# Reworked start-up (first modulation chunk, row norms, first projection unit), lagged modulation steps, deferred gate product and wider column products

A Trainium2 kernel in Tile, reviewed for correctness before it was run.

## The reference

~~~python
import jax, jax.numpy as jnp
from jax import lax
import numpy as np
D_MODEL = 2048
BATCH = 1
SEQ = 256
DEPTH = 1
D_MIX = D_MODEL
CONV_W = D_MIX // 2
CONV_GROUPS = 16
GLA_HEADS = 4
GLA_DV = D_MIX - CONV_W
HEAD_V = GLA_DV // GLA_HEADS
GLA_DK = GLA_DV // 2
HEAD_K = GLA_DK // GLA_HEADS
GATE_RANK = 16
GATE_TAU = 16
CHUNK = 64
CONV_K = 3
D_FF = 5632
EPS = 1e-6
D_IN = 3 * CONV_W + 2 * GLA_DK + 2 * GLA_DV + GATE_RANK
kernel_name = "hybrid_conv_gla_convffn_adaln"
def rmsnorm(x, w):
    x32 = x.astype(jnp.float32)
    y = x32 * lax.rsqrt(jnp.mean(x32 * x32, axis=-1, keepdims=True) + EPS)
    return (y * w.astype(jnp.float32)).astype(x.dtype)
def causal_dwconv3(u, w):
    s = u.shape[1]
    up = jnp.pad(u, ((0, 0), (CONV_K - 1, 0), (0, 0)))
    return up[:, :s] * w[0] + up[:, 1:s + 1] * w[1] + up[:, 2:] * w[2]
def gla_chunked(q, k, v, log_a):
    bsz, s, h, dk = q.shape
    dv = v.shape[-1]
    nc = s // CHUNK
    def to_chunks(t):
        return t.reshape(bsz, nc, CHUNK, h, t.shape[-1]).transpose(1, 0, 3, 2, 4).astype(jnp.float32)
    mask = jnp.tril(jnp.ones((CHUNK, CHUNK), dtype=bool))[None, None, :, :, None]
    def step(state, inp):
        qc, kc, vc, gc = inp
        b = jnp.cumsum(gc, axis=2)
        diff = b[:, :, :, None, :] - b[:, :, None, :, :]
        decay = jnp.exp(jnp.where(mask, diff, -jnp.inf))
        scores = jnp.einsum('bhid,bhjd,bhijd->bhij', qc, kc, decay)
        o = jnp.einsum('bhij,bhje->bhie', scores, vc) + jnp.einsum('bhid,bhde->bhie', qc * jnp.exp(b), state)
        b_last = b[:, :, -1:, :]
        state = jnp.exp(b_last[:, :, 0, :])[..., None] * state + jnp.einsum(
            'bhjd,bhje->bhde', kc * jnp.exp(b_last - b), vc)
        return state, o
    state0 = jnp.zeros((bsz, h, dk, dv), jnp.float32)
    _, o = lax.scan(step, state0, (to_chunks(q), to_chunks(k), to_chunks(v), to_chunks(log_a)))
    return o.transpose(1, 0, 3, 2, 4).reshape(bsz, s, h, dv)
def hybrid_mixer(h, w_in, conv_w, gate_w2, gate_b, gla_norm_w, w_out):
    bsz, s, _ = h.shape
    proj = h @ w_in
    splits = np.cumsum([CONV_W, CONV_W, CONV_W, GLA_DK, GLA_DK, GLA_DV, GLA_DV])
    cb, cc, cx, q, k, v, r, a_lr = jnp.split(proj, splits, axis=-1)
    y_conv = cb * causal_dwconv3(cc * cx, conv_w)
    log_a = jax.nn.log_sigmoid((a_lr @ gate_w2 + gate_b).astype(jnp.float32)) / GATE_TAU
    q = q.reshape(bsz, s, GLA_HEADS, HEAD_K) * (HEAD_K ** -0.5)
    k = k.reshape(bsz, s, GLA_HEADS, HEAD_K)
    v = v.reshape(bsz, s, GLA_HEADS, HEAD_V)
    log_a = log_a.reshape(bsz, s, GLA_HEADS, HEAD_K)
    o = gla_chunked(q, k, v, log_a).astype(h.dtype)
    o = rmsnorm(o, gla_norm_w) * jax.nn.silu(r.reshape(bsz, s, GLA_HEADS, HEAD_V))
    y_gla = o.reshape(bsz, s, GLA_DV)
    return jnp.concatenate([y_conv, y_gla], axis=-1) @ w_out
def conv_ffn(h, w_up, ffn_conv_w, w_down):
    u = causal_dwconv3(h @ w_up, ffn_conv_w)
    g, val = jnp.split(u, 2, axis=-1)
    return (jax.nn.silu(g) * val) @ w_down
def setup_inputs(seed: int = 0) -> dict:
    key = jax.random.key(seed)
    ks = jax.random.split(key, 20)
    n = jax.random.normal
    f = jnp.float32
    L = DEPTH
    return {
        "x": n(ks[0], (BATCH, SEQ, D_MODEL), f),
        "c": n(ks[1], (BATCH, D_MODEL), f),
        "w_mod": n(ks[2], (L, D_MODEL, 6 * D_MODEL), f) * (0.5 * D_MODEL ** -0.5),
        "b_mod": 0.01 * n(ks[3], (L, 6 * D_MODEL), f),
        "mix_pre_w": 1.0 + 0.05 * n(ks[4], (L, D_MODEL), f),
        "mix_post_w": 1.0 + 0.05 * n(ks[5], (L, D_MODEL), f),
        "w_in": n(ks[6], (L, D_MODEL, D_IN), f) * D_MODEL ** -0.5,
        "conv_w": n(ks[7], (L, CONV_K, CONV_W), f) * CONV_K ** -0.5,
        "gate_w2": n(ks[8], (L, GATE_RANK, GLA_DK), f) * GATE_RANK ** -0.5,
        "gate_b": 0.01 * n(ks[9], (L, GLA_DK), f),
        "gla_norm_w": 1.0 + 0.05 * n(ks[10], (L, HEAD_V), f),
        "w_out": n(ks[11], (L, D_MIX, D_MODEL), f) * D_MIX ** -0.5,
        "ffn_pre_w": 1.0 + 0.05 * n(ks[12], (L, D_MODEL), f),
        "ffn_post_w": 1.0 + 0.05 * n(ks[13], (L, D_MODEL), f),
        "w_up": n(ks[14], (L, D_MODEL, 2 * D_FF), f) * D_MODEL ** -0.5,
        "ffn_conv_w": n(ks[15], (L, CONV_K, 2 * D_FF), f) * CONV_K ** -0.5,
        "w_down": n(ks[16], (L, D_FF, D_MODEL), f) * D_FF ** -0.5,
    }
def reference(x, c, w_mod, b_mod, mix_pre_w, mix_post_w, w_in, conv_w, gate_w2, gate_b, gla_norm_w,
              w_out, ffn_pre_w, ffn_post_w, w_up, ffn_conv_w, w_down):
    c_act = jax.nn.silu(c)
    for l in range(DEPTH):
        mod = (c_act @ w_mod[l] + b_mod[l])[:, None, :]
        sh_m, sc_m, g_m, sh_f, sc_f, g_f = jnp.split(mod, 6, axis=-1)
        h = rmsnorm(x, mix_pre_w[l]) * (1 + sc_m) + sh_m
        y = hybrid_mixer(h, w_in[l], conv_w[l], gate_w2[l], gate_b[l], gla_norm_w[l], w_out[l])
        x = x + g_m * rmsnorm(y, mix_post_w[l])
        h = rmsnorm(x, ffn_pre_w[l]) * (1 + sc_f) + sh_f
        y = conv_ffn(h, w_up[l], ffn_conv_w[l], w_down[l])
        x = x + g_f * rmsnorm(y, ffn_post_w[l])
    return x
_drawn_inputs = setup_inputs
def setup_inputs(seed=0):
    import zlib
    import numpy as np
    out = dict(_drawn_inputs(seed))
    spreads = {}
    factors = {'b_mod': 3.431,
     'mix_post_w': 3.486,
     'gate_b': 8.0,
     'gla_norm_w': 7.809,
     'ffn_pre_w': 2.985,
     'ffn_post_w': 3.92}
    for name, (base, spread) in spreads.items():
        noise = np.random.default_rng([zlib.crc32(name.encode()), seed]).standard_normal(out[name].shape)
        drawn = base * np.exp(spread * noise) if base else spread * noise
        out[name] = __import__('jax').numpy.asarray(drawn.astype(out[name].dtype))
    for name, factor in factors.items():
        out[name] = (out[name] * factor).astype(out[name].dtype)
    return out
~~~

## The kernel before

This version passed the check below.

Parts that the change does not touch are left out, as marked.

~~~python
from contextlib import ExitStack
import concourse.bass as bass
from concourse import mybir
from concourse._compat import with_exitstack
F32 = mybir.dt.float32
F32R = mybir.dt.float32r
BF16 = mybir.dt.bfloat16
U8 = mybir.dt.uint8
AF = mybir.ActivationFunctionType
ALU = mybir.AluOpType
AX = mybir.AxisListType
P = 128
D = 2048
T = 256
KT = D // P
DFF = 5632
EPS = 1e-6
NMIX = 48
HEADS = 4
TAU = 16.0
QS = 128.0 ** -0.5
CHUNKS = (2, 4, 5, 5)
PLAIN = ()
NMASK = 6
XRE = 5
NA = 10
G0 = 3
SQ = 1
LEAD = 2
S0 = 61
R0 = 1
ORD = (5, 0, 11, 16, 1, 12, 6, 17, 2, 13, 7, 18, 3, 14, 8, 19, 4, 15, 9, 20, 10, 21)
NBIG = 20
XLD = (0, 8)
NLD = (3, 14)
GATE = (18, 19, 20, 21)
SILU = (17, 18)
CONV = (9, 12, 13, 15)
MODS = (10, 21, 31, 44, 68)
F2_AT = (68, 73, 16)
FULL = (5, 9, 13)
FULL1 = ()
FULL2 = ()
NRAW = 6
NHI = 3
NLO = 3
NHF = 3
class Unit:
    def __init__(self, prep, low, mm, fin=()):
        self.prep, self.low, self.mm, self.fin = prep, low, mm, fin
        self.early, self.pre, self.mid, self.late = [], [], [], []
        self.hold = 0
def spread(steps, units):
    places = [p for u in units for p in (u.early, u.mid)]
    for i, f in enumerate(steps):
        places[i * len(places) // len(steps)].append(f)
def drive(units):
    due = {}
    n = len(units)
    units[0].prep()
    units[0].low()
    units[1].prep()
    for i, u in enumerate(units):
        for f in u.early:
            f()
        if not u.hold:
            if i + 2 < n:
                units[i + 2].prep()
            if i + 1 < n:
                units[i + 1].low()
        elif u.hold == 3:
            units[i + 1].low()
        for f in u.pre:
            f()
        u.mm()
        for f in u.mid:
            f()
        if u.hold in (1, 2):
            units[i + 2].prep()
        for f in due.pop(i, ()):
            f()
        for f in u.late:
            f()
        for lag, f in enumerate(u.fin):
            due.setdefault(i + 1 + lag, []).append(f)
    for i in sorted(due):
        for f in due[i]:
            f()
@with_exitstack
def layer_kernel(ctx: ExitStack, tc, x, c, w_mod, b_mod, mix_pre_w, mix_post_w, w_in, conv_w, gate_w2, gate_b,
# ... lines 91 to 94 left out
    const = ctx.enter_context(tc.tile_pool(name="const", bufs=1))
    small = ctx.enter_context(tc.tile_pool(name="small", bufs=1))
    big = ctx.enter_context(tc.tile_pool(name="big", bufs=NBIG))
    wts = ctx.enter_context(tc.tile_pool(name="wts", bufs=2))
    dram = ctx.enter_context(tc.tile_pool(name="dram", bufs=1, space=bass.MemoryType.DRAM))
    psp = ctx.enter_context(tc.tile_pool(name="psp", bufs=8, space=bass.MemoryType.PSUM))
    uid = [0]
    def nm(s):
        uid[0] += 1
        return f"{s}_{uid[0]}"
    def slot(shape, dt=F32):
        return big.tile(shape, dt, tag="big", name=nm("big"))
    def bank(shape):
        return psp.tile(shape, F32, tag="ps", name=nm("ps"))
    def col(n, name, dt=F32):
        return const.tile([P, n], dt, tag=name, name=name)
    def raw_tile(shape):
        return wts.tile(shape, F32, tag="raw", name=nm("raw"), bufs=NRAW)
    def stt(o, a, s, b, op0=ALU.mult, op1=ALU.add):
        nc.vector.scalar_tensor_tensor(o, a, s, b, op0=op0, op1=op1)
    def high(raw, shape):
        hi = wts.tile(shape, F32R, tag="wh", name=nm("wh"), bufs=NHI)
        nc.scalar.copy(hi, raw)
        return hi
    def low(raw, hi, shape):
        lo = wts.tile(shape, F32R, tag="wl", name=nm("wl"), bufs=NLO)
        nc.vector.tensor_sub(lo, raw, hi.bitcast(F32))
        return lo
    c_sb = col(KT, "c_sb")
    nc.scalar.dma_start(c_sb, c.rearrange("b (p j) -> p (b j)", j=KT))
    c_act = col(KT, "c_act")
    nc.scalar.activation(c_act, c_sb, AF.Silu)
    w_mod_v = w_mod.rearrange("(p j) (s n) -> p j s n", j=KT, s=6)
    b_mod_v = b_mod.rearrange("l (s n) -> l s n", s=6)
    def mod_steps(s0, n, a, w, nj, first=False):
        accs, cur = [], {}
        def step(j):
            if j == 0:
                acc = cur["acc"] = (slot([P, n, w]) if n * w <= 1024 else
                                    wts.tile([P, n, w], F32, tag="macc", name=nm("macc"), bufs=2))
                accs.extend(acc[:, s, :] for s in range(n))
                if first:
                    cur["b"] = slot([1, n, w])
                    nc.gpsimd.dma_start(cur["b"], b_mod_v[:, s0:s0 + n, a:a + w])
                else:
                    nc.gpsimd.memset(acc, 0.0)
                    nc.gpsimd.dma_start(acc[0:1, :, :], b_mod_v[:, s0:s0 + n, a:a + w])
            m = nj if j < KT - nj or nj < 4 else 2
            if j % m == 0:
                cur["r"] = raw_tile([P, m, n, w])
                if m == 1:
                    nc.sync.dma_start(cur["r"][:, 0, :, :], w_mod_v[:, j, s0:s0 + n, a:a + w])
                else:
                    for s in range(n):
                        nc.sync.dma_start(cur["r"][:, :, s, :], w_mod_v[:, j:j + m, s0 + s, a:a + w])
            src, cj = cur["r"][:, j % m, :, :], c_act[:, j:j + 1]
            if first and j == 0:
                nc.vector.tensor_scalar_mul(cur["acc"], src, cj)
            else:
                stt(cur["acc"], src, cj, cur["acc"])
            if first and j == 3:
                nc.vector.tensor_add(cur["acc"][0:1], cur["acc"][0:1], cur["b"])
        return accs, [lambda j=j: step(j) for j in range(KT)]
    accs0, steps0 = mod_steps(0, 2, 0, CHUNKS[0] * P, 4 if CHUNKS[0] < 3 else 2, True)
    ident = col(P, "ident")
    nc.scalar.dma_start(ident, ident_in)
    ones = col(P, "ones")
    nc.gpsimd.memset(ones, 1.0)
    ones_r = col(P, "ones_r", F32R)
    nc.scalar.copy(ones_r, ones)
    eps_t = col(1, "eps_t")
    nc.gpsimd.memset(eps_t, EPS)
    xs = [[None, None], [None, None]]
    NSV = 58
    sv_r = const.tile([NSV, P], F32, tag="sv_r", name="sv_r")
    sv = col(NSV, "sv")
    def small_columns():
        ps = bank([P, NSV])
        nc.tensor.transpose(ps, sv_r, ident[:NSV, :NSV])
        nc.vector.tensor_copy(sv, ps)
    pre_c, fpre_c = sv[:, 0:16], sv[:, 16:32]
    def conv_c(k, o):
        return sv[:, 32 + k * 8 + o:33 + k * 8 + o]
    fcw = const.tile([P, 3, 88], F32, tag="fcw", name="fcw")
    def load_fcw():
        fr = slot([88, 3, P])
        nc.gpsimd.dma_start(fr, ffn_conv_w.rearrange("l k (o p) -> (l o) k p", p=P))
        ps = bank([P, 3, 88])
        for k in range(3):
            nc.tensor.transpose(ps[:, k, :], fr[:, k, :], ident[:88, :88])
        nc.scalar.copy(fcw, ps)
    gla = {}
    alr_w = const.tile([P, KT, 16], F32, tag="alr_w", name="alr_w")
    def load_small():
        nc.gpsimd.dma_start(sv_r[0:16, :], mix_pre_w.rearrange("l (o p) -> (l o) p", p=P))
        nc.gpsimd.dma_start(sv_r[16:32, :], ffn_pre_w.rearrange("l (o p) -> (l o) p", p=P))
        nc.gpsimd.dma_start(sv_r[32:56, :], conv_w.rearrange("l k (o p) -> (l k o) p", p=P))
        nc.gpsimd.dma_start(sv_r[56:58, :], gla_norm_w.rearrange("l (o p) -> (l o) p", p=P))
    def load_gate():
# ... lines 194 to 196 left out
    def load_x(t):
        for h in range(2):
            xs[t][h] = slot([P, 1024])
            nc.sync.dma_start(xs[t][h], x[t * P:(t + 1) * P, h * 1024:(h + 1) * 1024])
    masks = const.tile([P, NMASK, P], U8, tag="masks", name="masks")
    def load_masks():
        masks_f = slot([P, NMASK, P])
        nc.gpsimd.dma_start(masks_f, masks_in)
        nc.gpsimd.tensor_copy(masks, masks_f)
    reset = col(T, "reset")
    nc.gpsimd.memset(reset, 1.0)
    for i in range(4):
        nc.gpsimd.memset(reset[:, i * 64:i * 64 + 1], 0.0)
    def split_acc(accs):
        n = len(accs)
        hi = wts.tile([P, n, 2048 // n], F32R, tag="wh", name=nm("wh"), bufs=NHI)
        lo = wts.tile([P, n, 2048 // n], F32R, tag="wl", name=nm("wl"), bufs=NLO)
        for s in range(n):
            nc.scalar.copy(hi[:, s, :], accs[s])
        for s in range(n):
            nc.vector.tensor_sub(lo[:, s, :], accs[s], hi[:, s, :].bitcast(F32))
            accs.append((hi[:, s, :], lo[:, s, :]))
    def mod_columns(accs, n, pre, tagname):
        ash = const.tile([P, 2 * n], F32, tag=tagname, name=nm("ash"))
        st = {}
        def products(tiles=None):
            r = ones if len(accs) == 2 else ones_r
            if "ps" not in st:
                st["ps"] = bank([P, 2 * n, 2])
            for o in (range(2 * n) if tiles is None else tiles):
                cs = slice((o % n) * P, (o % n + 1) * P)
                terms = (accs[o // n],) if len(accs) == 2 else accs[2 + o // n]
                for j, t in enumerate(terms):
                    nc.tensor.matmul(st["ps"][:, o, :], t[:, cs], r[:, 0:2], start=j == 0, stop=j == len(terms) - 1)
        def columns():
            nc.vector.tensor_copy(ash[:, :n], st["ps"][:, :n, 0])
            stt(ash[:, n:], st["ps"][:, n:, 0], 1.0, pre, ALU.add, ALU.mult)
        return ash, products, columns
    def mod_rows(accs, post, tiles):
        parts = []
        def load():
            parts.extend(tiles())
            for h, g in enumerate(parts):
                nc.gpsimd.dma_start(g, post[:, h * 1024:(h + 1) * 1024].rearrange("a n -> (a n)")
                                    .partition_broadcast(P))
        def half(h):
            terms, r = (accs[1], ones_r) if len(accs) == 2 else ((accs[0],), ones)
            for q in range(2):
                s, cs = slice(q * 512, (q + 1) * 512), slice(h * 1024 + q * 512, h * 1024 + (q + 1) * 512)
                ps = bank([P, 512])
                for j, term in enumerate(terms):
                    nc.tensor.matmul(ps, r, term[:, cs], start=j == 0, stop=j == len(terms) - 1)
                nc.vector.tensor_mul(parts[h][:, s], ps, parts[h][:, s])
            gpw[h] = parts[h]
        return load, half
    def std_of(ss, n, name):
        s1 = small.tile([P, 1], F32, tag=name + "s", name=nm(name))
        nc.vector.tensor_reduce(s1, ss[:, :n], AX.X, ALU.add)
        r = small.tile([P, 1], F32, tag=name + "r", name=nm(name))
        nc.scalar.activation(r, s1, AF.Sqrt, bias=eps_t, scale=1.0 / D)
        return r
    def part_of(ss, n, name):
        b = small.tile([P, 1], F32, tag=name + "b", name=nm(name))
# ... lines 260 to 265 left out
    def root_of(ss, n, b, name):
        r = small.tile([P, 1], F32, tag=name + "r", name=nm(name))
        nc.scalar.activation(r, ss[:, n - 1:n], AF.Sqrt, bias=b, scale=1.0 / D)
        return r
    def rstd_of(ss, n, name):
        r = std_of(ss, n, name)
        nc.vector.reciprocal(r, r)
        return r
    def warm_sqrt():
        w = small.tile([P, 1], F32, tag="warm", name=nm("warm"))
        nc.scalar.activation(w, eps_t, AF.Sqrt)
    def square_sum(src, dst):
        jk = wts.tile([P, 512], BF16, tag="junk", name=nm("junk"), bufs=1)
        nc.scalar.activation(jk[:, :src.shape[-1]], src, AF.Square, accum_out=dst)
    def norm_squares(t, name):
        ss = small.tile([P, 4], F32, tag=name + "ss", name=nm(name))
        for h in range(4):
            square_sum(xs[t][h // 2][:, (h % 2) * 512:(h % 2 + 1) * 512], ss[:, h:h + 1])
        return ss
    def turn_norm(src, kts, ps=None, ts=(0, 1)):
        ps = ps or bank([P, 2, T])
        for i, k in enumerate(kts):
            for t in ts:
                nc.tensor.transpose(ps[:, i, t * P:(t + 1) * P], src[t][k // 8][:, (k % 8) * P:(k % 8 + 1) * P], ident)
        return ps
    def modulate(ps, kts, ash, n, base, hf):
        for i, k in enumerate(kts):
            b = k - base
            nc.scalar.activation(hf[:, i, :], ps[:, i, :], AF.Identity,
                                 bias=ash[:, b:b + 1], scale=ash[:, n + b:n + b + 1])
    def act_high(kts, hf, hts):
        j, i0, m = kts[0] // 2, kts[0] % 2, len(kts)
        if j not in hts:
# ... lines 299 to 301 left out
        return d, src
    def act_low(d, src):
        nc.vector.tensor_sub(d[:, :, 1, :], src, d[:, :, 0, :].bitcast(F32))
    def hf_tile():
        return wts.tile([P, 2, T], F32, tag="hf", name=nm("hf"), bufs=NHF)
    def pairs(a, b):
        res = []
        while a < b:
# ... lines 310 to 312 left out
        return res
    bounds = [0]
    for n in CHUNKS:
        bounds.append(bounds[-1] + n)
    names = ("cb0", "cb1", "cc0", "cc1", "cx0", "cx1", "q", "k", "v0", "v1", "r0", "r1")
    proj = {}
    alr = const.tile([17, T], F32, tag="alr", name="alr")
    nc.gpsimd.memset(alr, 1.0)
    hts, h32 = {}, {}
    hf0 = slot([P, CHUNKS[0], T])
    written, left = set(), {}
    def evac(ci, pair, ps):
        name = names[pair // 2]
        if name not in proj:
            proj[name] = slot([P, 4, T])
        dst = proj[name][:, (pair % 2) * 2:(pair % 2) * 2 + 2, :]
        if pair not in written:
            written.add(pair)
            nc.scalar.activation(dst, ps, AF.Copy, scale=QS if name == "q" else 1.0)
        elif name == "q":
            stt(dst, ps, QS, dst)
        else:
            nc.vector.tensor_add(dst, dst, ps)
    def modulate_chunk(ci, ash, early=None):
        k0, k1 = bounds[ci], bounds[ci + 1]
        kept = []
        def first():
            for kts in pairs(k0, k1):
                ps = early.pop(0) if early else turn_norm(xs, kts)
                hf = hf0[:, kts[0]:kts[-1] + 1, :] if ci == 0 else hf_tile()
                modulate(ps, kts, ash, CHUNKS[ci], k0, hf)
                for i, k in enumerate(kts):
                    h32.setdefault(ci, {})[k] = hf[:, i, :]
                kept.append((kts, hf, act_high(kts, hf, hts)))
        def second():
            ps = bank([P, T])
            for kts, hf, parts in kept:
                for i, k in enumerate(kts):
                    nc.tensor.matmul(ps[:16, :], alr_w[:, k, :], hf[:, i, :], start=(k == k0), stop=(k == k1 - 1))
                if parts:
                    act_low(*parts)
            kept.append(ps)
        def third():
            ps = kept.pop()
            if ci == 0:
                nc.vector.tensor_copy(alr[:16, :], ps[:16, :])
            else:
                nc.vector.tensor_add(alr[:16, :], alr[:16, :], ps[:16, :])
        return first, second, third
    def in_units(ci):
        k0, n = bounds[ci], CHUNKS[ci]
        if ci == 0:
            groups = [tuple(range(g, g + 4)) for g in list(range(0, 24, 4)) + list(range(44, 20, -4))]
        elif ci == 1:
            groups = [tuple(range(g, g + 4)) for g in list(range(24, 48, 4)) + list(range(0, 24, 4))]
        elif ci == 2:
            groups = [tuple(range(g, g + 3)) for g in list(range(21, -1, -3)) + list(range(45, 23, -3))]
        else:
            groups = [tuple(range(g, g + 3)) for g in (24, 27, 30, 33)] + [(36, 37), (38, 39)]
            for o, m in ((0, 3), (3, 3), (6, 2)):
                groups += [tuple(range(g + o, g + o + m)) for g in (8, 16, 0)]
            groups += [(40, 41, 42), (43, 44, 45), (46, 47)]
        keep = ((12, 13, 14, 15), (8, 9, 10, 11), (12, 13, 14), ())[ci]
        banks, done, begun, more = {}, {}, {}, {}
        def unit(tiles, plain):
            m = len(tiles)
            cur = {}
            def prep():
                r = raw_tile([P, n, m * P])
                nc.sync.dma_start(r, w_in[k0 * P:(k0 + n) * P, tiles[0] * P:(tiles[-1] + 1) * P]
                                  .rearrange("(k p) n -> p k n", p=P))
                cur["w"] = (r,) if plain else (high(r, [P, n, m * P]),)
                cur["r"] = r
            def lows():
                if not plain:
                    cur["w"] += (low(cur["r"], cur["w"][0], [P, n, m * P]),)
            def mm():
                w = cur["w"]
                for o, nt in enumerate(tiles):
                    if nt // 2 not in banks:
                        more[nt // 2] = nt // 2 in left
                        banks[nt // 2] = left.pop(nt // 2) if more[nt // 2] else bank([P, 2, T])
                    ps = banks[nt // 2][:, nt % 2, :]
                    cs = slice(o * P, (o + 1) * P)
                    for kk in range(n):
                        k = k0 + kk
                        st = kk == 0 and not begun.get(nt // 2) and not more[nt // 2]
                        sp = kk == n - 1 and begun.get(nt // 2) == 1 and nt // 2 not in keep
                        if plain:
                            nc.tensor.matmul(ps, w[0][:, kk, cs], h32[ci][k], start=st, stop=sp)
                        else:
                            ht = hts[k // 2]
                            nc.tensor.matmul(ps, w[0][:, kk, cs], ht[:, k % 2, 0, :], start=st, stop=False)
                            nc.tensor.matmul(ps, w[0][:, kk, cs], ht[:, k % 2, 1, :], start=False, stop=False)
                            nc.tensor.matmul(ps, w[1][:, kk, cs], ht[:, k % 2, 0, :], start=False, stop=sp)
                    begun[nt // 2] = begun.get(nt // 2, 0) + 1
                    if begun[nt // 2] == 2 and nt // 2 in keep:
                        left[nt // 2] = banks[nt // 2]
            def fin():
                for p in dict.fromkeys(nt // 2 for nt in tiles):
                    done[p] = done.get(p, 0) + sum(nt // 2 == p for nt in tiles)
                    if done[p] == 2 and p not in keep:
                        evac(ci, p, banks[p])
            return Unit(prep, lows, mm, [fin])
        return [unit(g, i in (PLAIN, FULL1, FULL2, FULL)[ci]) for i, g in enumerate(groups)]
    mts = {}
    def conv_pair(i):
        s = slice((i % 2) * 2, (i % 2) * 2 + 2)
        def first():
            cb, cc, cx = (proj[n + str(i // 2)][:, s, :] for n in ("cb", "cc", "cx"))
            nc.vector.tensor_mul(cc, cc, cx)
            for j in range(2):
                nc.scalar.activation(cx[:, j, :], cc[:, j, :], AF.Copy, scale=conv_c(2, 2 * i + j))
        def second():
            cb, cc, cx = (proj[n + str(i // 2)][:, s, :] for n in ("cb", "cc", "cx"))
            for tap, d in ((1, 1), (0, 2)):
                for j in range(2):
                    stt(cx[:, j, d:], cc[:, j, :T - d], conv_c(tap, 2 * i + j), cx[:, j, d:])
            nc.vector.tensor_mul(cb, cb, cx)
            mts[i] = slot([P, 2, 2, T], F32R)
            nc.scalar.copy(mts[i][:, :, 0, :], cb)
        def third():
            cb = proj["cb" + str(i // 2)][:, s, :]
            nc.vector.tensor_sub(mts[i][:, :, 1, :], cb, mts[i][:, :, 0, :].bitcast(F32))
        return first, second, third
    flat = lambda a: a.rearrange("p h t -> p (h t)")
    halves = lambda a, w: flat(a).rearrange("p (n a w) -> p n a w", a=2, w=w)
    def gla_gate0():
        b = gla["b"] = slot([P, HEADS, T])
        gla["qk"] = [slot([P, HEADS, T]) for _ in range(2)]
        pss = []
        for hh in range(2):
# ... lines 445 to 487 left out
    def gla_level(lv):
# ... lines 489 to 510 left out
        def decay():
# ... lines 512 to 523 left out
            else:
                nc.scalar.activation(kq[:, :, 0:128], kq[:, :, 0:128], AF.Exp, scale=-1.0 / TAU)
                nc.scalar.activation(kq[:, :, 128:192], b[:, :, 128:192], AF.Exp, scale=1.0 / TAU)
                nc.scalar.activation(kq[:, :, 192:256], kq[:, :, 192:256], AF.Exp, scale=1.0 / TAU)
        def mult():
            b, kq, q, k = tensors()
            for a, i in ((k, 0), (q, 1)):
# ... lines 531 to 533 left out
                nc.vector.tensor_mul(d, d, halves(a, w)[:, :, i, :])
        def products():
            b, kq, q, k = tensors()
            if lv == -1:
# ... lines 538 to 554 left out
    def gla_out():
        st = {}
        def outputs():
            v, s = gla["v"], gla["s"]
            st["ss"] = small.tile([P, 2 * HEADS], F32, tag="gss", name="gss")
# ... lines 560 to 572 left out
        def norms():
# ... lines 574 to 577 left out
            rs = small.tile([P, 2 * HEADS], F32, tag="grs", name="grs")
# ... lines 579 to 607 left out
    ssy = [small.tile([P, 4], F32, tag=f"ssy{t}", name=f"ssy{t}") for t in range(2)]
# ... lines 609 to 612 left out
    def z_value(t, n, ps):
# ... lines 614 to 616 left out
        nc.vector.tensor_mul(zs[t][n // 2][:, cs], ps, gpw[n // 2][:, cs])
    def dense(ps, a, i, t, w, kk, ns, st, sp):
        ts_ = slice(t * P, (t + 1) * P)
        nc.tensor.matmul(ps, a[:, i, 0, ts_], w[0][:, kk, ns], start=st, stop=False)
        nc.tensor.matmul(ps, a[:, i, 0, ts_], w[1][:, kk, ns], start=False, stop=False)
        nc.tensor.matmul(ps, a[:, i, 1, ts_], w[0][:, kk, ns], start=False, stop=sp)
    def out_units(nh):
        pss, ws = {}, {}
        def block(k, t, n):
            dense(pss[t, n], mts[k // 2], k % 2, t, ws[k // 2], k % 2, slice(n * 512, (n + 1) * 512), k == 0, k == 15)
        def unit(k2):
            cur = {}
            def prep():
                r = raw_tile([P, 2, 1024])
                nc.sync.dma_start(r, w_out[k2 * 256:(k2 + 1) * 256, nh * 1024:(nh + 1) * 1024]
# ... lines 632 to 661 left out
    def ffn_stages(og, mode, pss):
# ... lines 663 to 669 left out
        def summed(dst):
            for o in range(4):
                nc.scalar.copy(dst[:, o, :], pss[o][:, 1, :])
            for o in range(4):
                nc.vector.tensor_add(dst[:, o, :], dst[:, o, :], pss[o][:, 0, :])
        def first():
            if mode == "part":
                part[og] = slot([P, 4, T])
# ... lines 678 to 693 left out
            if mode == "all":
                taps(0)
        def second():
            if mode == "rest":
                taps(0)
            taps(2)
        def third():
            if val:
                nc.vector.tensor_mul(gs[gi], gs[gi], st["c"])
# ... lines 703 to 708 left out
    def up_units(og, ks, mode):
        c0 = og * 512 if og < 11 else DFF + (og - 11) * 512
        pss = []
        def unit(k0):
            cur = {}
            def prep():
                r = raw_tile([P, 4, 512])
                nc.sync.dma_start(r, w_up[k0 * P:(k0 + 4) * P, c0:c0 + 512].rearrange("(k p) n -> p k n", p=P))
# ... lines 717 to 720 left out
            def mm():
# ... lines 722 to 732 left out
                for o in range(4):
                    for kk in range(2 * apart, 4):
# ... lines 735 to 738 left out
                        nc.tensor.matmul(pss[o][:, 1, :], wl[:, kk, cs], h2[k // 2][:, k % 2, 0, :],
                                         start=False, stop=(last and kk == 3))
            def banks():
                if not pss:
                    pss.extend(bank([P, 2, T]) for _ in range(4))
# ... lines 744 to 748 left out
    NK = DFF // P
    LASTK = 3
# ... lines 751 to 765 left out
    def down_unit(k):
        cur = {}
        def prep():
            r = raw_tile([P, 2048])
            nc.sync.dma_start(r, w_down[k * P:(k + 1) * P, :])
# ... lines 771 to 794 left out
        def mm():
            if k < NK - LASTK:
                down[k] = cur["w"]
                todo = {0: [(0, 0)], 1: [(1, 0), (0, 1), (1, 1)]}.get(k, [(k, 0), (k, 1)])
                for kk, t in todo:
                    for n in range(4):
                        if kk == 0:
                            down["ps"][t, n] = bank([P, 512])
                        dense(down["ps"][t, n], gts[kk // 2], kk % 2, t, down[kk], 0,
                              slice(n * 512, (n + 1) * 512), kk == 0, False)
            elif k == NK - 1:
                for t in range(2):
                    for n in range(4):
                        for kl in range(NK - LASTK, NK):
                            his, los = down[kl]
                            dense(down["ps"][t, n], gts[kl // 2], kl % 2, t, (his[n // 2], los[n // 2]), 0,
                                  slice((n % 2) * 512, (n % 2 + 1) * 512), False, kl == NK - 1)
        def fin():
            for t in range(2):
                zs[t][0] = zs[t][1] = None
            for t in range(2):
                for n in range(4):
# ... lines 817 to 819 left out
                        b = part_of(ssy[t], 4, f"rz{t}")
                    if n == 3:
                        r = root_of(ssy[t], 4, b, f"rz{t}")
                    if n == 0:
                        z_value(t, n, ps)
                    else:
                        nc.vector.tensor_mul(ps, ps, gpw[n // 2][:, (n % 2) * 512:(n % 2 + 1) * 512])
                finish_row(t, r)
        return Unit(prep, lows, mm, [fin] if k == NK - 1 else [])
    for j, f in enumerate(steps0):
        f()
        if j in XLD:
            load_x(XLD.index(j))
        if j == 0:
            load_small()
        if j in NLD:
            t = NLD.index(j)
            r = rstd_of(norm_squares(t, f"n1{t}"), 4, f"n1{t}")
            e = CHUNKS[0] * P
            nc.vector.tensor_scalar_mul(xs[t][0][:, :e], xs[t][0][:, :e], r)
            nc.scalar.activation(xs[t][0][:, e:], xs[t][0][:, e:], AF.Copy, scale=r)
            nc.scalar.activation(xs[t][1], xs[t][1], AF.Copy, scale=r)
    nc.sync.dma_start(alr_w, w_in[:, 6144:6160].rearrange("(k p) n -> p k n", p=P))
    small_columns()
    early = [turn_norm(xs, kts, None, (0,)) for kts in pairs(0, CHUNKS[0])]
    for kts, ps in zip(pairs(0, CHUNKS[0]), early):
        turn_norm(xs, kts, ps, (1,))
    ash, products, columns = mod_columns(accs0, CHUNKS[0], pre_c[:, :CHUNKS[0]], "ash0")
    products()
    columns()
    for f in modulate_chunk(0, ash, early):
        f()
    chunks = [in_units(ci) for ci in range(len(CHUNKS))]
    outs = [out_units(nh) for nh in range(2)]
    owait = outs[0] + outs[1]
    allin = [u for c in chunks for u in c] + owait
    ends = []
    for c in chunks:
        ends.append((ends[-1] if ends else 0) + len(c))
    at, seconds = 0, []
    for ci in range(1, len(CHUNKS)):
        n, us = CHUNKS[ci], chunks[ci - 1]
        st = {}
        st["accs"], steps = mod_steps(0, 2, bounds[ci] * P, n * P, 2 if n <= 4 else 1)
        spread(steps, allin[at:MODS[ci - 1]])
        at = MODS[ci - 1]
        def cols(ci=ci, n=n, st=st):
            st["ash"], products, st["columns"] = mod_columns(st["accs"], n, pre_c[:, bounds[ci]:bounds[ci + 1]], f"ash{ci}")
            products()
        def mod0(ci=ci, st=st):
            st["columns"]()
            st["m"] = modulate_chunk(ci, st["ash"])
            st["m"][0]()
        us[-LEAD].early.append(cols)
        us[-LEAD].late.append(mod0)
        seconds.append((us[-LEAD + 1].late,
                        lambda st=st: st["m"][1]()))
        seconds.append((chunks[ci][0].mid, lambda st=st: st["m"][2]()))
    tail = chunks[-1] + owait
    gacc, gsteps = mod_steps(2, 1, 0, 2048, 1)
    spread(gsteps, [u for i, u in enumerate(allin) if at <= i < MODS[3]])
    load, half = mod_rows(gacc, mix_post_w, lambda: [slot([P, 1024]) for _ in range(2)])
    r0 = 2
    owait[r0].late.append(load)
    for h in range(2):
        owait[r0 + R0 + 1].mid.append(lambda h=h, half=half: half(h))
    f1, fsteps = mod_steps(3, 2, 0, 1024, 1)
    spread(fsteps, [u for i, u in enumerate(allin) if MODS[3] <= i < MODS[4]])
    for place, f in seconds:
        place.append(f)
    st_f = {}
    def f_columns(i, accs):
        st_f[i], products, columns = mod_columns(accs, 8, fpre_c[:, i * 8:i * 8 + 8], f"ashf{i}")
        products()
        columns()
    chunks[2][0].late.append(load_gate)
    chunks[2][2].late.append(load_masks)
    tail[0].late.append(gla_gate0)
    tail[1].late.append(gla_gate1)
    tail[2].early.append(gla_gate2)
    tail[2].late.append(gla_gate3)
    tail[3].pre.append(gla_gate4)
    levels = [-1, 0, 1, 2, 3, 4, 5, 6, 7]
    tail[3].late.append(gla_s)
# ... lines 904 to 914 left out
    GO = G0 + len(levels) + 3
# ... lines 916 to 931 left out
    for t in range(2):
        owait[XRE + t].late.append(lambda t=t: load_x(t))
    owait[9].late.append(load_fcw)
    A = [0, 11, 1, 12, 2, 13, 3, 14, 4, 15, 5, 16, 6, 17][:NA]
# ... lines 936 to 941 left out
    def second_norm():
        fin, = owait[-1].fin
        owait[-1].fin = []
        products, columns = st_f["c"]
        sums = [small.tile([P, 4], F32, tag=f"n2{t}ss", name=f"n2{t}ss") for t in range(2)]
        def residual(t, ry, qs):
            for q in qs:
                s = slice((q % 2) * 512, (q % 2 + 1) * 512)
                stt(xs[t][q // 2][:, s], zs[t][q // 2][:, s], ry, xs[t][q // 2][:, s])
        def wide_square(t, h, i):
            nc.scalar.activation(zs[t][h], xs[t][h], AF.Square, accum_out=sums[t][:, i:i + 1])
        def narrow_square(t, q, i):
            square_sum(xs[t][q // 2][:, (q % 2) * 512:(q % 2 + 1) * 512], sums[t][:, i:i + 1])
        def diagonal(t, r):
            if t == 0:
                st_f["dg"] = slot([P, 2, P])
            st_f["d", t] = d = st_f["dg"][:, t, :]
            if t == 0:
                nc.scalar.activation(d, ident, AF.Copy, scale=r)
            else:
                nc.vector.tensor_scalar_mul(d, ident, r)
        banks = st_f["ps"] = [bank([P, 2, T]) for _ in range(4)]
        for g, m in ((4, 4), (8, 3), (12, 3)):
            products(range(g, g + 4))
            keep_busy(banks[3], m)
        fin(((0, 0),))
        b = part_of(ssy[0], 4, "ry0")
        fin(((0, 1),))
        ry = root_of(ssy[0], 4, b, "ry0")
        nc.vector.reciprocal(ry, ry)
        fin(((1, 0),), "s")
        residual(0, ry, range(4))
        wide_square(0, 0, 0)
        fin(((1, 0),), "v")
# ... lines 976 to 981 left out
        fin(((1, 1),), "v")
        nc.vector.reciprocal(ry, ry)
        residual(1, ry, range(2))
        nc.vector.reciprocal(r0, r0)
        diagonal(0, r0)
        wide_square(1, 0, 0)
        residual(1, ry, range(2, 4))
        narrow_square(1, 2, 1)
        narrow_square(1, 3, 2)
        b1 = part_of(sums[1], 3, "n21")
        columns()
        for j in range(4):
            turn_scaled(j, 0)
        r1 = root_of(sums[1], 3, b1, "n21")
        nc.vector.reciprocal(r1, r1)
        diagonal(1, r1)
        st_f["r"] = [r0, r1]
    def keep_busy(ps, n):
        wh = s1[0].weights()
        for _ in range(n):
            nc.tensor.matmul(ps, ones_r, wh[:, 0, :], start=True, stop=True)
    def turn_scaled(j, t):
        for i in range(2):
            k = j * 2 + i
            nc.tensor.matmul(st_f["ps"][j][:, i, t * P:(t + 1) * P], xs[t][0][:, k * P:(k + 1) * P], st_f["d", t],
                             start=True, stop=True)
    def put_away():
        late = small.tile([P, 1], F32, tag="late", name="late")
        nc.gpsimd.tensor_copy(late, st_f["d", 1][:, 0:1])
        for t in range(2):
            for h in range(2):
                if h:
                    scale_part(t, st_f["r"][t])
                away[t, h] = dram.tile([P, 1024], F32, tag=f"away{t}{h}", name=f"away{t}{h}")
                nc.gpsimd.dma_start(away[t, h], xs[t][h])
    def fetch():
        for t in range(2):
            for h in range(2):
                xs[t][h] = slot([P, 1024])
                nc.gpsimd.dma_start(xs[t][h], away[t, h])
    def scale_part(t, r):
        hx[t][1] = slot([P, 1024])
        nc.scalar.activation(hx[t][1], xs[t][1], AF.Copy, scale=r)
    def turned(j):
# ... lines 1026 to 1054 left out
    def first_columns():
        st_f[0], *st_f["c"] = mod_columns(f1, 8, fpre_c[:, 0:8], "ashf0")
        st_f["c"][0](range(4))
    owait[-2].mid.append(first_columns)
    owait[-1].hold, s1[0].hold = 3, 2
    f2, fsteps2 = mod_steps(3, 2, 1024, 1024, 1)
    spread(fsteps2, allin[F2_AT[0]:F2_AT[1]] + s1[2:F2_AT[2]])
    owait[-1].mid.append(second_norm)
    s1[0].pre.append(norm_part0)
    s1[0].mid.append(norm_part1)
# ... lines 1065 to 1080 left out
    def rows2():
        g = wts.tile([P, 2048], F32, tag="macc", name="gpw2", bufs=2)
# ... lines 1083 to 1090 left out
    downs[8].late.append(fetch)
    drive([u for c in chunks for u in c] + owait + s1 + s2 + downs)
_INS = ['x', 'c', 'w_mod', 'b_mod', 'mix_pre_w', 'mix_post_w', 'w_in', 'conv_w', 'gate_w2', 'gate_b', 'gla_norm_w',
        'w_out', 'ffn_pre_w', 'ffn_post_w', 'w_up', 'ffn_conv_w', 'w_down']
_OUTS = [((1, 256, 2048), 'float32')]
# ... lines 1096 to 1106 left out
def build(nc, tc_args=None, arrays=None):
    import concourse.tile as _tile
    args = []
    for name, a in arrays.items():
        args.append(nc.dram_tensor(f"in_{name}_dram", a.shape, mybir.dt.from_np(a.dtype), kind="ExternalInput").ap())
    for i, (shape, dtype) in enumerate(_OUTS):
        args.append(nc.dram_tensor(f"out_{i}_dram", shape, getattr(mybir.dt, dtype), kind="ExternalOutput").ap())
# ... lines 1114 to 1127 left out
~~~

## The change

The change shortens the time before the first projection matmuls and keeps the tensor engine active there. The first modulation weights are loaded ahead into raw and big slots, each x row tile is squared in two wide passes, and filler matmuls run between the early transposes. The first projection unit runs its three split-precision terms one after another, and the row scaling that chunk 0 does not need moves into the drive loop. Later chunks use each modulation row one step after loading it, and chunks 0 and 1 share one gate-logit product in the middle of chunk 1.

~~~diff
--- before.py
+++ after.py
@@ -30,22 +30,26 @@
 S0 = 61
 R0 = 1
 ORD = (5, 0, 11, 16, 1, 12, 6, 17, 2, 13, 7, 18, 3, 14, 8, 19, 4, 15, 9, 20, 10, 21)
 NBIG = 20
-XLD = (0, 8)
-NLD = (3, 14)
+XLD = (4, 8)
+NLD = (9, 13)
 GATE = (18, 19, 20, 21)
 SILU = (17, 18)
 CONV = (9, 12, 13, 15)
-MODS = (10, 21, 31, 44, 68)
+MODS = (10, 22, 32, 48, 68)
+CHUNK1 = 12
 F2_AT = (68, 73, 16)
 FULL = (5, 9, 13)
 FULL1 = ()
 FULL2 = ()
 NRAW = 6
 NHI = 3
 NLO = 3
 NHF = 3
+BUSY = (9, 1, 3)
+WSLOT = 4
+GATE1 = 4
 class Unit:
     def __init__(self, prep, low, mm, fin=()):
         self.prep, self.low, self.mm, self.fin = prep, low, mm, fin
         self.early, self.pre, self.mid, self.late = [], [], [], []
@@ -56,11 +60,8 @@
         places[i * len(places) // len(steps)].append(f)
 def drive(units):
     due = {}
     n = len(units)
-    units[0].prep()
-    units[0].low()
-    units[1].prep()
     for i, u in enumerate(units):
         for f in u.early:
             f()
         if not u.hold:
@@ -123,48 +124,71 @@
     c_sb = col(KT, "c_sb")
     nc.scalar.dma_start(c_sb, c.rearrange("b (p j) -> p (b j)", j=KT))
     c_act = col(KT, "c_act")
     nc.scalar.activation(c_act, c_sb, AF.Silu)
+    eps_t = col(1, "eps_t")
+    nc.vector.memset(eps_t, EPS)
+    warm = col(1, "warm")
+    nc.scalar.activation(warm, eps_t, AF.Sqrt)
     w_mod_v = w_mod.rearrange("(p j) (s n) -> p j s n", j=KT, s=6)
     b_mod_v = b_mod.rearrange("l (s n) -> l s n", s=6)
-    def mod_steps(s0, n, a, w, nj, first=False):
-        accs, cur = [], {}
+    def mod_steps(s0, n, a, w, nj, lag=0):
+        accs, cur, rows = [], {}, []
+        def use(j, r):
+            stt(cur["acc"], r, c_act[:, j:j + 1], cur["acc"])
         def step(j):
+            if j >= KT:
+                use(*rows.pop(0))
+                return
             if j == 0:
                 acc = cur["acc"] = (slot([P, n, w]) if n * w <= 1024 else
                                     wts.tile([P, n, w], F32, tag="macc", name=nm("macc"), bufs=2))
                 accs.extend(acc[:, s, :] for s in range(n))
-                if first:
-                    cur["b"] = slot([1, n, w])
-                    nc.gpsimd.dma_start(cur["b"], b_mod_v[:, s0:s0 + n, a:a + w])
-                else:
-                    nc.gpsimd.memset(acc, 0.0)
-                    nc.gpsimd.dma_start(acc[0:1, :, :], b_mod_v[:, s0:s0 + n, a:a + w])
+                nc.gpsimd.memset(acc, 0.0)
+                nc.gpsimd.dma_start(acc[0:1, :, :], b_mod_v[:, s0:s0 + n, a:a + w])
             m = nj if j < KT - nj or nj < 4 else 2
             if j % m == 0:
                 cur["r"] = raw_tile([P, m, n, w])
                 if m == 1:
                     nc.sync.dma_start(cur["r"][:, 0, :, :], w_mod_v[:, j, s0:s0 + n, a:a + w])
                 else:
                     for s in range(n):
                         nc.sync.dma_start(cur["r"][:, :, s, :], w_mod_v[:, j:j + m, s0 + s, a:a + w])
-            src, cj = cur["r"][:, j % m, :, :], c_act[:, j:j + 1]
-            if first and j == 0:
-                nc.vector.tensor_scalar_mul(cur["acc"], src, cj)
-            else:
-                stt(cur["acc"], src, cj, cur["acc"])
-            if first and j == 3:
-                nc.vector.tensor_add(cur["acc"][0:1], cur["acc"][0:1], cur["b"])
-        return accs, [lambda j=j: step(j) for j in range(KT)]
-    accs0, steps0 = mod_steps(0, 2, 0, CHUNKS[0] * P, 4 if CHUNKS[0] < 3 else 2, True)
+            rows.append((j, cur["r"][:, j % m, :, :]))
+            if j >= lag:
+                use(*rows.pop(0))
+        return accs, [lambda j=j: step(j) for j in range(KT + lag)]
+    W0 = CHUNKS[0] * P
+    first_acc = slot([P, 2, W0])
+    first_b = slot([1, 2, W0])
+    first_rows = {}
+    def first_load(j, m, tile):
+        r = tile([P, m, 2, W0])
+        for s in range(2):
+            nc.sync.dma_start(r[:, :, s, :], w_mod_v[:, j:j + m, s, 0:W0])
+        for i in range(m):
+            first_rows[j + i] = r[:, i, :, :]
+    def first_step(j):
+        cj = c_act[:, j:j + 1]
+        if j == 0:
+            nc.vector.tensor_scalar_mul(first_acc, first_rows[j], cj)
+        else:
+            stt(first_acc, first_rows[j], cj, first_acc)
+        if j == 3:
+            nc.vector.tensor_add(first_acc[0:1], first_acc[0:1], first_b)
     ident = col(P, "ident")
-    nc.scalar.dma_start(ident, ident_in)
+    nc.gpsimd.dma_start(ident, ident_in)
+    nc.gpsimd.dma_start(first_b, b_mod_v[:, 0:2, 0:W0])
     ones = col(P, "ones")
     nc.gpsimd.memset(ones, 1.0)
     ones_r = col(P, "ones_r", F32R)
-    nc.scalar.copy(ones_r, ones)
-    eps_t = col(1, "eps_t")
-    nc.gpsimd.memset(eps_t, EPS)
+    nc.vector.tensor_copy(ones_r, ones)
+    busy_r = slot([P, 4, P], F32R)
+    nc.vector.tensor_copy(busy_r, ones.unsqueeze(1).to_broadcast([P, 4, P]))
+    def keep_busy(n):
+        ps = bank([P, 4, P])
+        for i in range(n):
+            nc.tensor.matmul(ps, ones_r, busy_r, start=i == 0, stop=i == n - 1)
     xs = [[None, None], [None, None]]
     NSV = 58
     sv_r = const.tile([NSV, P], F32, tag="sv_r", name="sv_r")
     sv = col(NSV, "sv")
@@ -221,17 +245,17 @@
         st = {}
         def products(tiles=None):
             r = ones if len(accs) == 2 else ones_r
             if "ps" not in st:
-                st["ps"] = bank([P, 2 * n, 2])
+                st["ps"] = bank([P, 4 * n + P])
             for o in (range(2 * n) if tiles is None else tiles):
                 cs = slice((o % n) * P, (o % n + 1) * P)
                 terms = (accs[o // n],) if len(accs) == 2 else accs[2 + o // n]
                 for j, t in enumerate(terms):
-                    nc.tensor.matmul(st["ps"][:, o, :], t[:, cs], r[:, 0:2], start=j == 0, stop=j == len(terms) - 1)
+                    nc.tensor.matmul(st["ps"][:, 2 * o:2 * o + P], t[:, cs], r, start=j == 0, stop=j == len(terms) - 1)
         def columns():
-            nc.vector.tensor_copy(ash[:, :n], st["ps"][:, :n, 0])
-            stt(ash[:, n:], st["ps"][:, n:, 0], 1.0, pre, ALU.add, ALU.mult)
+            nc.vector.tensor_copy(ash[:, :n], st["ps"][:, 0:2 * n:2])
+            stt(ash[:, n:], st["ps"][:, 2 * n:4 * n:2], 1.0, pre, ALU.add, ALU.mult)
         return ash, products, columns
     def mod_rows(accs, post, tiles):
         parts = []
         def load():
@@ -335,31 +359,52 @@
             nc.vector.tensor_add(dst, dst, ps)
     def modulate_chunk(ci, ash, early=None):
         k0, k1 = bounds[ci], bounds[ci + 1]
         kept = []
+        def at_once():
+            n = CHUNKS[0]
+            for kts in pairs(k0, k1):
+                ps, hf = early.pop(0), hf0[:, kts[0]:kts[-1] + 1, :]
+                d = hts[kts[0] // 2] = slot([P, 2, 2, T], F32R)
+                ab = [(ash[:, n + k:n + k + 1], ash[:, k:k + 1]) for k in kts]
+                for i, (a, b) in enumerate(ab):
+                    nc.scalar.activation(d[:, i, 0, :], ps[:, i, :], AF.Identity, bias=b, scale=a)
+                for i, (a, b) in enumerate(ab):
+                    nc.vector.tensor_scalar(hf[:, i, :], ps[:, i, :], a, b, op0=ALU.mult, op1=ALU.add)
+                    h32.setdefault(ci, {})[kts[i]] = hf[:, i, :]
+                act_low(d, hf)
+                kept.append((kts, hf, None))
         def first():
+            if early:
+                at_once()
+                return
             for kts in pairs(k0, k1):
-                ps = early.pop(0) if early else turn_norm(xs, kts)
-                hf = hf0[:, kts[0]:kts[-1] + 1, :] if ci == 0 else hf_tile()
+                ps = turn_norm(xs, kts)
+                hf = hf_tile()
                 modulate(ps, kts, ash, CHUNKS[ci], k0, hf)
                 for i, k in enumerate(kts):
                     h32.setdefault(ci, {})[k] = hf[:, i, :]
                 kept.append((kts, hf, act_high(kts, hf, hts)))
         def second():
-            ps = bank([P, T])
             for kts, hf, parts in kept:
-                for i, k in enumerate(kts):
-                    nc.tensor.matmul(ps[:16, :], alr_w[:, k, :], hf[:, i, :], start=(k == k0), stop=(k == k1 - 1))
                 if parts:
                     act_low(*parts)
-            kept.append(ps)
-        def third():
-            ps = kept.pop()
-            if ci == 0:
-                nc.vector.tensor_copy(alr[:16, :], ps[:16, :])
-            else:
-                nc.vector.tensor_add(alr[:16, :], alr[:16, :], ps[:16, :])
-        return first, second, third
+                for i, k in enumerate(kts):
+                    gate_terms.append((k, hf[:, i, :]))
+        return first, second
+    gate_terms, gate_ps = [], []
+    def gate_products():
+        ps = bank([P, T])
+        for i, (k, h) in enumerate(gate_terms):
+            nc.tensor.matmul(ps[:16, :], alr_w[:, k, :], h, start=i == 0, stop=i == len(gate_terms) - 1)
+        gate_ps.append((ps, gate_terms[0][0] == 0))
+        gate_terms.clear()
+    def gate_sum():
+        ps, is_first = gate_ps.pop(0)
+        if is_first:
+            nc.vector.tensor_copy(alr[:16, :], ps[:16, :])
+        else:
+            nc.vector.tensor_add(alr[:16, :], alr[:16, :], ps[:16, :])
     def in_units(ci):
         k0, n = bounds[ci], CHUNKS[ci]
         if ci == 0:
             groups = [tuple(range(g, g + 4)) for g in list(range(0, 24, 4)) + list(range(44, 20, -4))]
@@ -373,13 +418,13 @@
                 groups += [tuple(range(g + o, g + o + m)) for g in (8, 16, 0)]
             groups += [(40, 41, 42), (43, 44, 45), (46, 47)]
         keep = ((12, 13, 14, 15), (8, 9, 10, 11), (12, 13, 14), ())[ci]
         banks, done, begun, more = {}, {}, {}, {}
-        def unit(tiles, plain):
+        def unit(tiles, plain, by_parts=False):
             m = len(tiles)
             cur = {}
             def prep():
-                r = raw_tile([P, n, m * P])
+                r = slot([P, n, m * P]) if ci == 0 and tiles[0] < 4 * WSLOT else raw_tile([P, n, m * P])
                 nc.sync.dma_start(r, w_in[k0 * P:(k0 + n) * P, tiles[0] * P:(tiles[-1] + 1) * P]
                                   .rearrange("(k p) n -> p k n", p=P))
                 cur["w"] = (r,) if plain else (high(r, [P, n, m * P]),)
                 cur["r"] = r
@@ -391,8 +436,18 @@
                 for o, nt in enumerate(tiles):
                     if nt // 2 not in banks:
                         more[nt // 2] = nt // 2 in left
                         banks[nt // 2] = left.pop(nt // 2) if more[nt // 2] else bank([P, 2, T])
+                if by_parts:
+                    for j, (wi, xl) in enumerate(((0, 0), (1, 0), (0, 1))):
+                        for kk in range(n):
+                            for o, nt in enumerate(tiles):
+                                nc.tensor.matmul(banks[nt // 2][:, nt % 2, :], w[wi][:, kk, o * P:(o + 1) * P],
+                                                 hts[(k0 + kk) // 2][:, (k0 + kk) % 2, xl, :],
+                                                 start=(j == 0 and kk == 0 and nt % 2 == 0),
+                                                 stop=(j == 2 and kk == n - 1 and nt % 2 == 1))
+                    return
+                for o, nt in enumerate(tiles):
                     ps = banks[nt // 2][:, nt % 2, :]
                     cs = slice(o * P, (o + 1) * P)
                     for kk in range(n):
                         k = k0 + kk
@@ -413,9 +468,9 @@
                     done[p] = done.get(p, 0) + sum(nt // 2 == p for nt in tiles)
                     if done[p] == 2 and p not in keep:
                         evac(ci, p, banks[p])
             return Unit(prep, lows, mm, [fin])
-        return [unit(g, i in (PLAIN, FULL1, FULL2, FULL)[ci]) for i, g in enumerate(groups)]
+        return [unit(g, i in (PLAIN, FULL1, FULL2, FULL)[ci], ci == 0 and i == 0) for i, g in enumerate(groups)]
     mts = {}
     def conv_pair(i):
         s = slice((i % 2) * 2, (i % 2) * 2 + 2)
         def first():
@@ -825,32 +880,60 @@
                     else:
                         nc.vector.tensor_mul(ps, ps, gpw[n // 2][:, (n % 2) * 512:(n % 2 + 1) * 512])
                 finish_row(t, r)
         return Unit(prep, lows, mm, [fin] if k == NK - 1 else [])
-    for j, f in enumerate(steps0):
-        f()
+    for j in range(0, 12, 4):
+        first_load(j, 4, raw_tile)
         if j in XLD:
             load_x(XLD.index(j))
-        if j == 0:
-            load_small()
+    for j in range(12, KT, 2):
+        first_load(j, 2, slot)
+    load_small()
+    chunks = [in_units(ci) for ci in range(len(CHUNKS))]
+    e = CHUNKS[0] * P
+    rs = {}
+    def halves_squared(t):
+        ss, jk = small.tile([P, 4], F32, tag=f"n1{t}ss", name=nm("ss")), slot([P, 1024])
+        for h in range(2):
+            nc.scalar.activation(jk, xs[t][h], AF.Square, accum_out=ss[:, h:h + 1])
+        return ss
+    def norm_rows(t):
+        r = rs[t]
+        nc.vector.reciprocal(r, r)
+        nc.vector.tensor_scalar_mul(xs[t][0][:, :e], xs[t][0][:, :e], r)
+    def rest_of_rows(t):
+        nc.scalar.activation(xs[t][0][:, e:], xs[t][0][:, e:], AF.Copy, scale=rs[t])
+        nc.scalar.activation(xs[t][1], xs[t][1], AF.Copy, scale=rs[t])
+    ss = halves_squared(0)
+    for j in range(KT):
+        first_step(j)
+        if j == 7:
+            small_columns()
         if j in NLD:
             t = NLD.index(j)
-            r = rstd_of(norm_squares(t, f"n1{t}"), 4, f"n1{t}")
-            e = CHUNKS[0] * P
-            nc.vector.tensor_scalar_mul(xs[t][0][:, :e], xs[t][0][:, :e], r)
-            nc.scalar.activation(xs[t][0][:, e:], xs[t][0][:, e:], AF.Copy, scale=r)
-            nc.scalar.activation(xs[t][1], xs[t][1], AF.Copy, scale=r)
-    nc.sync.dma_start(alr_w, w_in[:, 6144:6160].rearrange("(k p) n -> p k n", p=P))
-    small_columns()
+            rs[t] = std_of(ss, 2, f"n1{t}")
+            if t == 0:
+                ss = halves_squared(1)
+        if j - 1 in NLD:
+            norm_rows(NLD.index(j - 1))
     early = [turn_norm(xs, kts, None, (0,)) for kts in pairs(0, CHUNKS[0])]
+    keep_busy(BUSY[0])
     for kts, ps in zip(pairs(0, CHUNKS[0]), early):
         turn_norm(xs, kts, ps, (1,))
-    ash, products, columns = mod_columns(accs0, CHUNKS[0], pre_c[:, :CHUNKS[0]], "ash0")
+    keep_busy(BUSY[1])
+    ash, products, columns = mod_columns([first_acc[:, i, :] for i in range(2)], CHUNKS[0], pre_c[:, :CHUNKS[0]], "ash0")
     products()
+    keep_busy(BUSY[2])
+    chunks[0][0].prep()
+    chunks[0][0].low()
     columns()
-    for f in modulate_chunk(0, ash, early):
-        f()
-    chunks = [in_units(ci) for ci in range(len(CHUNKS))]
+    first, second = modulate_chunk(0, ash, early)
+    first()
+    second()
+    chunks[0][1].prep()
+    chunks[1][2].early.append(lambda: nc.sync.dma_start(alr_w, w_in[:, 6144:6160].rearrange("(k p) n -> p k n", p=P)))
+    chunks[0][1].late.append(lambda: rest_of_rows(0))
+    chunks[0][3].late.append(lambda: rest_of_rows(1))
     outs = [out_units(nh) for nh in range(2)]
     owait = outs[0] + outs[1]
     allin = [u for c in chunks for u in c] + owait
     ends = []
@@ -859,10 +942,10 @@
     at, seconds = 0, []
     for ci in range(1, len(CHUNKS)):
         n, us = CHUNKS[ci], chunks[ci - 1]
         st = {}
-        st["accs"], steps = mod_steps(0, 2, bounds[ci] * P, n * P, 2 if n <= 4 else 1)
-        spread(steps, allin[at:MODS[ci - 1]])
+        st["accs"], steps = mod_steps(0, 2, bounds[ci] * P, n * P, 2 if n <= 4 else 1, 1)
+        spread(steps, allin[max(at, CHUNK1 * (ci - 1)):MODS[ci - 1]])
         at = MODS[ci - 1]
         def cols(ci=ci, n=n, st=st):
             st["ash"], products, st["columns"] = mod_columns(st["accs"], n, pre_c[:, bounds[ci]:bounds[ci + 1]], f"ash{ci}")
             products()
@@ -871,11 +954,11 @@
             st["m"] = modulate_chunk(ci, st["ash"])
             st["m"][0]()
         us[-LEAD].early.append(cols)
         us[-LEAD].late.append(mod0)
-        seconds.append((us[-LEAD + 1].late,
-                        lambda st=st: st["m"][1]()))
-        seconds.append((chunks[ci][0].mid, lambda st=st: st["m"][2]()))
+        seconds.append((us[-LEAD + 1].late, lambda st=st: st["m"][1]()))
+        seconds.append((us[-LEAD + 1].late if ci > 1 else chunks[1][GATE1].mid, gate_products))
+        seconds.append((chunks[ci][0 if ci > 1 else GATE1 + 1].mid, gate_sum))
     tail = chunks[-1] + owait
     gacc, gsteps = mod_steps(2, 1, 0, 2048, 1)
     spread(gsteps, [u for i, u in enumerate(allin) if at <= i < MODS[3]])
     load, half = mod_rows(gacc, mix_post_w, lambda: [slot([P, 1024]) for _ in range(2)])
@@ -962,9 +1045,9 @@
                 nc.vector.tensor_scalar_mul(d, ident, r)
         banks = st_f["ps"] = [bank([P, 2, T]) for _ in range(4)]
         for g, m in ((4, 4), (8, 3), (12, 3)):
             products(range(g, g + 4))
-            keep_busy(banks[3], m)
+            hold_clock(banks[3], m)
         fin(((0, 0),))
         b = part_of(ssy[0], 4, "ry0")
         fin(((0, 1),))
         ry = root_of(ssy[0], 4, b, "ry0")
@@ -995,9 +1078,9 @@
         r1 = root_of(sums[1], 3, b1, "n21")
         nc.vector.reciprocal(r1, r1)
         diagonal(1, r1)
         st_f["r"] = [r0, r1]
-    def keep_busy(ps, n):
+    def hold_clock(ps, n):
         wh = s1[0].weights()
         for _ in range(n):
             nc.tensor.matmul(ps, ones_r, wh[:, 0, :], start=True, stop=True)
     def turn_scaled(j, t):
~~~

## The check

The check is the build for the chip, then a run in the instruction-level simulator with its race detector on. The run must end, and the outputs must be finite and agree with the reference within bounds. The ways it can end:

A. it passes
B. a data race: two accesses to the same memory (SBUF, PSUM or DRAM) that nothing orders, a PSUM bank conflict among them
C. a semaphore race: a wait that different increments can meet, or an increment or clear that is not ordered with a wait and can change what the wait sees
D. deadlock or hang: instructions wait on each other for ever, whether the build finds the cycle, the simulator stops, or the run times out
E. NaN or inf turns up in an output or on the way
F. wrong values: finite, but they differ from the reference by more than the check allows
G. a read of memory that was never written or still holds another tile's data, or an access out of bounds
H. the build refuses the kernel: no space, an operand or instruction that the hardware rules do not allow, or a check of the builder such as low-precision accumulation
I. the chip stops the program with an error

## The review, before the run

**Column products (least trusted).** `st["ps"][:, 2 * o:2 * o + P]` makes neighbouring outputs overlap. Output `o` destroys everything from column 2o up, so column 2o survives only if tiles run in ascending order.
- Every visible call ascends: `range(2 * n)`, or `range(4)` followed by 4, 8 and 12.
- The overlap is a write-after-write dependence on one engine, so the order holds.
- `start` clears written-bits, not data, and the hi/lo pair accumulates directly after its own start.
- The last column is 4n-2+P, within `4 * n + P`; n=8 gives 160 of 512.
- The reads `0:2 * n:2` and `2 * n:4 * n:2` hit exactly the columns 2o.

**First unit by parts.** `start` is set only on the even tile of each bank. The odd tile finds its bits cleared and overwrites, as the old order also relied on. `stop` falls on the last odd matmul. The early `return` skips `begun`, but pairs 0 and 1 lie wholly in this unit and are not in `keep`. The three terms are hi·hi, lo·hi and hi·lo, as before.

**Drive preamble.** Unit 0 `prep` and `low` and unit 1 `prep` now run before `drive`. Each still runs once, and unit 0 is ready before its `mm`.

**Modulation steps.** With lag 1 there are 17 steps, and step 16 uses row 15. The chunks have 12, 12, 16 and 18 units.
- Steps occupy units 0–9, 12–21 and 24–31; `cols` sits at 10, 22 and 38.
- Live raw tiles in the drive loop are at most two for units, three around chunk 3's plain units, plus two for modulation, against `NRAW` 6.
- `macc` never exceeds two: chunk 3 ends at 38, gacc begins at 32, and f1 begins at 48. The gacc rows are used at 62 and f2 starts at 68.

**Gate path.** `alr_w` loads at unit 14. The product at 16 holds six terms beginning with k=0, so `gate_sum` at 17 copies. Chunks 2 and 3 then add, with the last sum at unit 40 mid, ahead of `gla_gate0` at 40 late. Chunk 1 holds two of three `hf` tiles until 16, and chunk 2 writes its own at 22.

**Big slots (20).**
- Start-up peaks near 11.
- Unit 10 late holds 10 projections, 4 x tiles, `hts[0]`, `hf0` and two new `hts`, which is 18.
- Units 14–16 hold 12+4+2 plus `hf0`, which is 19.
- At unit 22 `hf0` is gone, and x half 0 is dead after the (6,7) transposes, so three new `hts` give 19.

**PSUM banks.** At units 16 and 17 there are two older banks, two current ones and the gate bank: 5 of 8. Each `keep_busy` bank is free after its own matmuls. `at_once` reads one bank from ScalarE and VectorE; Tile serialises same-bank pairs within a tensor.

**Row norms.** `std_of(ss, 2, …)` reads only the two written columns. `norm_rows` runs at j=10 and j=14, before the transposes. `rest_of_rows` runs at units 1 and 3, before the chunk 1 transposes at unit 10. The `rs` tiles have their own tags, so they survive.

**First accumulator.** Rows 0–11 come from three raw tiles and rows 12–15 from two slots. The bias is added once, at j=3. `small_columns` at j=7 precedes `columns`.

**at_once.** The low part is `hf` minus the rounded high part, so the pair still sums to `hf`. The `(scale, shift)` order matches `ash`.

**Space and names.** The only new constant is `warm`, one padded column; every new big tile is at most 1024 words. The old helper is renamed `hold_clock` at its visible call and definition. A hidden two-argument call to `keep_busy` would break the build, but none is visible.

What remains is a tight SBUF margin, builder acceptance of the strided PSUM slice and the broadcast copy, and unseen lines that depend on unit positions.

Chances: A 0.86, B 0.01, C 0.005, D 0.03, E 0.01, F 0.03, G 0.015, H 0.035, I 0.005.

Forecast: A.

## The result

The version passed the check. It also gave the right result on a Trainium2 chip.

## Why

The result is one pass, plus a right result on the chip. No run leaves any part of the change out, so the reasons below come from the code.

**Overlapping column outputs.** `st["ps"][:, 2 * o:2 * o + P]` writes 128 columns in steps of two. Tile o+1 overwrites everything from column 2o+2, so columns 2o and 2o+1 keep tile o's value only in ascending order. `range(2 * n)` ascends. The visible split calls do too: `range(4)`, then 4, 8 and 12 from `range(g, g + 4)`. The reads `0:2 * n:2` and `2 * n:4 * n:2` take exactly the even columns that survive. A descending loop, or groups called out of order, would have left finite wrong shifts and scales.

**First unit by parts.** Its loops run term, row, tile. The even tile of each bank starts with `nt % 2 == 0`. The odd tile follows without a start and overwrites, because the start cleared the written-bits of the whole bank. The Trainium skill's page "PSUM — Partial Sum Buffer" states that clearing rule. The earlier version, which passed, already used one start per bank. On the chip, a start on the odd tile as well would have cleared the even tile's bits, and the even tile's next matmul would have replaced its sum so far.

**Set-up moved out of `drive`.** Unit 0's `prep` and `low` and unit 1's `prep` stand before the call. `drive` then does unit 2's `prep` and unit 1's `low` at its first trip, so each runs once. Without unit 0's `low`, `w[1]` would not exist in its `mm`.

**Lagged rows.** With lag 1, step 0 loads and appends row 0 but uses no row. Steps 1 to 15 each use the row before, and step 16 uses row 15. `range(KT + lag)` supplies that last step. Without it each later chunk would lose one of sixteen rows.

**Gate sum.** The first product, at unit 16, holds k = 0 to 5, so `gate_terms[0][0] == 0` makes `gate_sum` copy at unit 17. Chunks 2 and 3 add. At each of their places `st["m"][1]()` is appended before `gate_products`, so the terms are there. `alr_w` is loaded at unit 14, before its first reader. The last sum is in unit 40's mid, ahead of `gla_gate0` in its late list.

**Buffers held longer.** Chunk 1's two `hf` tiles live to unit 16; chunk 2 needs all three from unit 22. A gate product placed after unit 22 would have made those writes wait for readers placed after them; `GATE1` itself can go no higher than 10 (unit 22's mid), because `chunks[1][GATE1 + 1]` must exist. Counting `hf0`, the 20 big slots reach 19 at units 14 to 16.

**PSUM at the start.** Even with nothing released, there is one bank each for the small columns, the early transposes and the column products. Three for `keep_busy` and two for unit 0 make eight of eight.

**Precision of the first chunk.** `at_once` takes the high part from ScalarE and `hf` from a VectorE multiply and add, which may differ in the last bit. `act_low` subtracts the stored high part from `hf`, so the low part absorbs the difference.

**Row norms.** `norm_rows` runs at j = 10 and 14, ahead of the early transposes. The remaining columns are scaled at units 1 and 3, and chunk 1 first transposes them at unit 10.

**Not settled.** The omitted lines, including the body of `act_high` and `pairs`, are taken to fit these counts. Whether the filler matmuls save time is not shown. The variants called wrong above were not run.

## On a chip

The result says the version was also right on a Trainium2 chip, so for this input the overwrite by the odd tile and the overlapping columns held on silicon. What stays open is speed, above all whether `keep_busy` keeps the tensor engine's clock up; the activity-driven clock gate is described in the Trainium skill's page "TensorE: Matmul & The Clock Gate", but no timing is shown.

## The review in hindsight

The forecast was right. The deciding step was tracing the least trusted place to its end: "column 2o survives only if tiles run in ascending order", followed by a check of every visible caller and of both strided reads. The unit positions it worked out for the lagged steps, the gate product and the slots agree with the code.

One gap is real. The PSUM count covered only units 16 and 17, while the start-up, where the new banks appear, got on bank use the single remark that "Each `keep_busy` bank is free after its own matmuls". Counted without any release, the start-up takes eight banks up to and including unit 0, which closes the point that far. "Start-up peaks near 11" also came without its items; about 15 big tiles are first written before `drive`, still under 20.

The residual doubts over the strided PSUM slice and the broadcast copy were fair, since the printed code does not settle them; both were accepted.

## What to carry to other kernels

When outputs in one PSUM bank are made to overlap on purpose, list every caller and check that the last write to each column that is read is the one meant for it. When work is moved out of a driver loop or lagged by a step, count that each call still happens exactly once and that the last lagged step exists. When a consumer is postponed, place it against the next writer of the same tag, and count slots and banks at the new position as well as at the start.
